# One modulated transformer layer with attention, gated linear attention and feed-forward

A Trainium2 kernel in Tile, and a series of changes to it. Each change is traced through the code, then its result is given.

The kernel runs one layer on 256 tokens plus 256 context tokens, in fp32 products built from a rounded `hi` part and a remainder `lo`. Weights stream through the `raw`, `whi` and `wlo` tiles; TensorE accumulates in PSUM banks of the tags `acc`, `main` (one slot) and `side` (three slots), and VectorE and ScalarE evacuate them. The first projections proceed in groups of contraction tiles, because the modulation columns `scale1` and `shift1` of the next group are still being computed beside them. Generators such as `gla_A` and `attend`, held in `beside`, are advanced between the matmuls of a block and drained after it. The scheduler derives semaphores and slot releases from the accesses, and `in_order`, `after` and `pe_seq` add ordering edges.

## The inputs

The reference program's inputs, by name, type and shape:

~~~text
x: float32 [1, 256, 2048]
c: float32 [1, 2048]
ctx: float32 [1, 256, 2048]
c_ctx: float32 [2048]
w_mod: float32 [1, 2048, 12288]
b_mod: float32 [1, 12288]
g_mix: float32 [1, 2048]
w_in: float32 [1, 2048, 13344]
q_norm: float32 [1, 128]
k_norm: float32 [1, 128]
attn_sink: float32 [1, 16]
w_gate_f: float32 [1, 16, 1024]
b_gate_f: float32 [1, 1024]
w_gate_b: float32 [1, 16, 1024]
b_gate_b: float32 [1, 1024]
gla_norm: float32 [1, 512]
w_attn_o: float32 [1, 2048, 2048]
w_gla_o: float32 [1, 2048, 2048]
w_out: float32 [1, 2048, 2048]
g_ffn: float32 [1, 2048]
w_up: float32 [1, 2048, 11264]
conv_w: float32 [1, 3, 11264]
conv_b: float32 [1, 11264]
w_down: float32 [1, 5632, 2048]
~~~

## The kernel

This version passes the check below. Parts that the changes do not touch are left out, as marked.

~~~python
from contextlib import ExitStack
import numpy as np
import concourse.bass as bass
import concourse.tile as tile
from concourse import mybir
F32 = mybir.dt.float32
F32R = mybir.dt.float32r
U8 = mybir.dt.uint8
AF = mybir.ActivationFunctionType
ALU = mybir.AluOpType
AX = mybir.AxisListType
PSUM = bass.MemoryType.PSUM
P = 128
D = 2048
T = 256
KT = D // P
HD = 128
GRID_W = 64
EPS = 1e-6
NEG = -3.0e38
QA, KA, VA, QB, KB, VB, RB = 0, 2048, 2560, 3072, 4096, 5120, 7168
LR, GA, GB = 9216, 9248, 11296
DFF = 5632
SCALE = HD ** -0.5
def layer_kernel(ctx, tc, A, out):
    nc = tc.nc
    V, S, G, PE = nc.vector, nc.scalar, nc.gpsimd, nc.tensor
    pool = lambda *a, **k: ctx.enter_context(tc.tile_pool(*a, **k))
# ... lines 29 to 40 left out
    def M(name, shape, dt=F32):
        return big.tile(shape, dt, name=name, tag="M")
    def W2(tag, name, shape, dt=F32):
        return f2.tile(shape, dt, name=name, tag=tag, bufs=F2_BUFS[tag])
    def bank(name, shape=(P, 512), side=False):
        return ps.tile(list(shape), F32, name=name, tag="side" if side else "main", bufs=3 if side else 1)
    def split(hi, lo, src):
        S.activation(hi, src, AF.Copy)
        return V.tensor_tensor(lo, src, hi.bitcast(F32), op=ALU.subtract).ins
    def in_order(*ins):
        for a, b in zip(ins, ins[1:]):
            tc.add_manual_dep(b, a.name, mybir.DependencyInfo(
                mybir.DependencyClass.NoSync, mybir.DependencyReason.DATA), reason="order")
    last, pin = [None], [None]
    opening = []
    def pe_seq(i):
        if opening and opening[0] is not i.ins:
            in_order(opening[0], i.ins)
            opening[:] = [i.ins]
        return i
    def mm(*a, **k):
        r = pe_seq(PE.matmul(*a, **k))
        last[0] = r.ins
        return r
    def after(i):
        if pin[0] is not None:
            tc.add_manual_dep(i.ins, pin[0].name, mybir.DependencyInfo(
                mybir.DependencyClass.NoSync, mybir.DependencyReason.DATA), reason="place among the products")
        return i
    def mm_b(*a, **k):
        return pe_seq(after(PE.matmul(*a, **k)))
    def turn_b(*a):
        return pe_seq(after(PE.transpose(*a)))
    chain = [None]
    def load(dst, src):
        d = nc.sync.dma_start(dst, src).ins
        if chain and chain[-1] is None:
            chain[:] = [d]
        elif chain:
            tc.add_manual_dep(d, chain[-1].name, mybir.DependencyInfo(
                mybir.DependencyClass.NoSync, mybir.DependencyReason.DATA), reason="order of loads")
            chain[:] = [d]
        return d
    ident = cst.tile([P, P], F32, name="ident")
# ... lines 85 to 87 left out
    crow = sm.tile([32, P], F32, name="crow", tag="t128", bufs=2)
    nc.scalar.dma_start(crow[0:16, :], A["c"][0].rearrange("(k p) -> k p", p=P))
    nc.scalar.dma_start(crow[16:32, :], A["c_ctx"].rearrange("(k p) -> k p", p=P))
    sel = cst.tile([P, 34], F32, name="sel")
    G.dma_start(sel, A["k_sel"])
    ones = cst.tile([P, P], F32, name="ones")
# ... lines 94 to 99 left out
    csd = dram.tile([KT, P], F32, name="csd")
# ... lines 101 to 105 left out
    def columns(name, parts, eng=G, put=None):
        rows = sm.tile([P, P], F32, name="rows", tag="t128", bufs=2)
        n = 0
        for ap in parts:
            k = ap.shape[0] // P
            eng.dma_start(rows[n:n + k, :], ap.rearrange("(k p) -> k p", p=P))
            n += k
        t = cst.tile([P, n], F32, name=name)
        def turn():
            pt = bank("pt_" + name, (P, P))
            turn_b(pt[:, :n], rows[:n, :], ident[:n, :n])
            V.tensor_copy(t, pt[:, :n])
        if put is None:
            turn()
        else:
            put(turn)
        return t
# ... lines 123 to 129 left out
    def defer(n, fn):
        later.append([n, fn])
    def flush():
        while later:
            later.pop(0)[1]()
    def aside():
        if beside:
            beside[2] += beside[1]
            while beside[2] >= 1.0:
                beside[2] -= 1.0
                next(beside[0], None)
    def midway():
        if beside:
            pin[0] = last[0]
            aside()
            pin[0] = None
# ... lines 146 to 159 left out
    def wload(src):
        n = src.shape[0] // P
        raw = wr.tile([P, 2, 512], F32, name="raw", tag="raw")
        load(raw[:, 0:n, :], src.rearrange("(c p) d -> p c d", p=P))
        return raw
    hold, last_lo = [], [None]
    early, hold_hi = [], []
    def wsplit(src):
        if early and isinstance(early[0], tuple):
            return early.pop(0)
        return wsplit_raw(early.pop(0) if early else wload(src), src.shape[0] // P)
    def wsplit_raw(raw, n=2):
        with tc.high_priority():
            hi = wh.tile([P, 2, 512], F32R, name="whi", tag="whi")
            lo = wh.tile([P, 2, 512], F32R, name="wlo", tag="wlo")
            j = S.activation(hi[:, 0:n, :], raw[:, 0:n, :], AF.Copy).ins
            i = V.tensor_tensor(lo[:, 0:n, :], raw[:, 0:n, :], hi[:, 0:n, :].bitcast(F32), op=ALU.subtract).ins
            before = hold.pop(0) if hold else None
            if before is not None:
                in_order(before, i)
            before = hold_hi.pop(0) if hold_hi else None
            if before is not None:
                in_order(before, j)
            last_lo[0] = i
        return hi, lo
    def proj_nat(w, r0, c0, kts, lhs, evac, by_tile=False, mid=None):
        banks = [acc.tile([P, 512], F32, name="acc", tag="acc") for _ in lhs]
        mms = []
        for k0 in kts[::2]:
            tick()
            nk = min(2, kts[-1] + 1 - k0)
            hi, lo = wsplit(w[r0 + k0 * P:r0 + (k0 + nk) * P, c0:c0 + 512])
            def part0(i):
                for k in range(nk):
                    kt = k0 + k
                    ahi, alo = lhs[i](kt)
                    mm(banks[i], ahi, hi[:, k, :], start=(kt == kts[0]), stop=False)
                    mms.append(mm(banks[i], alo, hi[:, k, :], start=False, stop=False).ins)
            def part1(i):
                for k in range(nk):
                    kt = k0 + k
                    mms.append(mm(banks[i], lhs[i](kt)[0], lo[:, k, :], start=False,
                                         stop=(kt == kts[-1])).ins)
            if by_tile and k0 + nk > kts[-1]:
                for i in range(len(lhs)):
                    if i == len(lhs) // 2:
                        midway()
                    part0(i)
                    part1(i)
                    if i:
                        in_order(end, mms[-4])
                    end = mms[-1]
            else:
                for part in (part0, part1):
                    for i in range(len(lhs)):
                        part(i)
                    if part is part0:
                        (mid or midway)()
        for i in range(len(lhs)):
            evac(i, banks[i])
    def proj_T(w, c0, kts, rhs, evac, mid=None):
        n = len(rhs)
        per = 2 // n
        banks = [acc.tile([P, 512], F32, name="acc", tag="acc") for _ in range(4 // per)]
        for k0 in kts[::2]:
            tick()
            nk = min(2, kts[-1] + 1 - k0)
            hi, lo = wsplit(w[k0 * P:(k0 + nk) * P, c0:c0 + 512])
            for part in range(2):
                if part:
                    (mid or midway)()
                for f in range(4):
                    for k in range(nk):
                        kt = k0 + k
                        w_ = (lo if part else hi)[:, k, f * P:(f + 1) * P]
                        for i, r in enumerate(rhs):
                            b = (f % per) if n == 1 else i
                            o = banks[f // per][:, b * T:(b + 1) * T]
                            ahi, alo = r(kt)
                            mm(o, w_, ahi, start=(kt == kts[0] and b == 0 and part == 0),
                                      stop=(kt == kts[-1] and part == 1), skip_group_check=True)
                            if part == 0:
                                mm(o, w_, alo, start=False, stop=False, skip_group_check=True)
        for i in range(len(banks)):
            evac(i, banks[i])
    def proj_pair(w, c0, kts, pair, banks, evac):
        for k0 in kts[::2]:
            tick()
# ... lines 248 to 253 left out
            for f in range(4):
                for k in range(nk):
                    mm(banks[f][:, 0:T], lo[:, k, f * P:(f + 1) * P], pair(k0 + k)[:, 0, :],
                              start=False, stop=(k0 + k == kts[-1]), skip_group_check=True)
        for f in range(4):
            evac(f, banks[f])
    ALL = list(range(KT))
    def mod_both(part, t0, n, dst, put=None):
        a = []
        c0, w = part * D + t0 * P, n * P
        nk = 16 // n
        def step(k0):
            if k0 == 0:
                a.append(bank(f"pm{part}_{t0}", (P, w), side=True))
            raw = M("mraw", [P, nk, w])
            load(raw, w_mod[k0 * P:(k0 + nk) * P, c0:c0 + w].rearrange("(c p) d -> p c d", p=P))
            for k in range(nk):
                kt = k0 + k
                q = 32 * (kt % 4)
                mm_b(a[0][q:q + 32, :], cS[:, kt, :], raw[:, k, :], start=(kt < 4), stop=(kt >= 12))
            if k0 == KT - nk:
                tr = W2("fb", "mtr", [P, n, 4, 32])
                V.transpose(tr.rearrange("p a b c -> p (a b c)"), a[0])
                a.append(tr)
                if put is not None:
                    put(end)
        def end():
            pc = bank(f"pcol{part}_{t0}", (32, n * 4, 2))
            mm_b(pc, sel[:, 0:32], a[1].rearrange("p a b c -> p (a b) c")[:, :, 0:2], start=True, stop=True)
            pv = pc.rearrange("p (a b) c -> p b c a", b=4)
            for b4 in range(4):
                V.tensor_copy(dst[32 * b4:32 * b4 + 32, :, t0:t0 + n], pv[:, b4, :, :])
            b0 = part * 16 + t0
            d = dst[:, :, t0:t0 + n]
            V.tensor_tensor(d, d, bmod[:, b0:b0 + n].unsqueeze(1).to_broadcast([P, 2, n]), op=ALU.add)
        steps = [lambda k0=k0: step(k0) for k0 in range(0, KT, nk)]
        return steps if put is not None else steps + [end]
    def mod_latent(parts, begin=None):
        seq = [(part, dst, h, j) for h in range(2) for part, dst in parts for j in range(KT)]
        raws, row = {}, []
        def get(i):
            if 0 <= i < len(seq) and i not in raws:
                part, _, h, j = seq[i]
                raws[i] = wr.tile([P, 2, 512], F32, name="raw", tag="raw").rearrange("p a b -> p (a b)")
                load(raws[i], A["w_modT"][part - 2, h, j])
        def half(h):
            row[:] = [f2.tile([P, 1024], F32, name="csrow", tag="mod", bufs=1)]
            load(row[0], csd[8 * h:8 * h + 8, :].rearrange("k p -> (k p)").partition_broadcast(P))
        def step(i):
            part, dst, h, j = seq[i]
            get(i)
            get(i + 1)
            d = dst[:, j:j + 1]
            b0 = part * 16 + j
            i0 = V.tensor_tensor_reduce(out=raws[i], in0=raws[i], in1=row[0], scale=1.0,
                                        scalar=d if h else bmod[:, b0:b0 + 1],
                                        op0=ALU.mult, op1=ALU.add, accum_out=d).ins
            if begin is not None and i == 0:
                in_order(begin, i0)
            in_order(last_lo[0], i0)
        n = len(seq) // 2
        idle_ = lambda: None
        return ([lambda: half(0), idle_] + [lambda i=i: step(i) for i in range(n)]
                + [lambda: half(1), idle_] + [lambda i=i: step(i) for i in range(n, 2 * n)])
    def rows_from_cols(name, col):
        pt = bank("pt_" + name, (KT, P), side=True)
        turn_b(pt, col, ident)
        row = sm.tile([KT, P], F32, name="row", tag="t128", bufs=2)
        S.activation(row, pt, AF.Copy)
        d = dram.tile([KT, P], F32, name="d" + name)
# ... lines 324 to 327 left out
    shift1 = cst.tile([P, 2, KT], F32, name="shift1")
    scale1 = cst.tile([P, 2, KT], F32, name="scale1")
    shift2 = cst.tile([P, KT], F32, name="shift2")
    scale2 = cst.tile([P, KT], F32, name="scale2")
    gcol1 = cst.tile([P, KT], F32, name="gcol1")
    gcol2 = cst.tile([P, KT], F32, name="gcol2")
    def rms_scale(ss, n, shape):
        v = sm.tile(shape, F32, name="msq", tag="msq")
        r = sm.tile(shape, F32, name="rstd", tag="rstd")
        t = sm.tile(shape, F32, name="newt", tag="newt")
        V.tensor_scalar(v, ss, 1.0 / n, EPS, op0=ALU.mult, op1=ALU.add)
        S.activation(r, v, AF.Ln)
        S.activation(r, r, AF.Exp, scale=-0.5)
        V.tensor_tensor(t, r, r, op=ALU.mult)
        V.tensor_tensor(t, t, v, op=ALU.mult)
        V.tensor_scalar(t, t, -0.5, 1.5, op0=ALU.mult, op1=ALU.add)
        V.tensor_tensor(r, r, t, op=ALU.mult)
        return r
# ... lines 346 to 352 left out
    def load_tokens(s):
        x = []
        for t in range(2):
            x_ = x00
            if s or t:
                x_ = M(f"x{s}{t}", [P, D])
                load(x_, A["ctx" if s else "x"][0][t * P:(t + 1) * P, :])
            x.append(x_)
        return x
    def square(eng, x_, t, ss):
        junk = (kbt, vb0)[t].rearrange("p a b -> p (a b)")
        if eng is S:
            return S.activation(junk, x_, AF.Square, accum_out=ss[:, t:t + 1]).ins
        return V.scalar_tensor_tensor(junk, x_, 1.0, x_, op0=ALU.mult, op1=ALU.mult,
                                      accum_out=ss[:, t:t + 1]).ins
# ... lines 368 to 382 left out
    def factors(ss):
        cols = rms_scale(ss, D, [P, 2])
        dgs = [sm.tile([P, P], F32, name="dg", tag="t128", bufs=2) for _ in range(2)]
        for t in range(2):
            V.tensor_scalar(dgs[t], ident, cols[:, t:t + 1], None, op0=ALU.mult)
        return dgs
    def factor_row(s, dgs):
        pr = bank("pr", (P, T), side=True)
        for t in range(2):
            pe_seq(PE.matmul(pr[:, t * P:(t + 1) * P], ones[:, 0:P], dgs[t], start=True, stop=True))
        r = W2("fa", f"rrow{s}", [P, T])
        S.activation(r, pr, AF.Copy)
        rrow1.append(r)
    def h_tok(s, t):
        return lambda kt: (hh[s][kt // 8][:, kt % 8, t * P:(t + 1) * P],
                           hl[s][kt // 8][:, kt % 8, t * P:(t + 1) * P])
    def h_all(s):
        return lambda kt: (hh[s][kt // 8][:, kt % 8, :], hl[s][kt // 8][:, kt % 8, :])
    h_x = [h_tok(0, 0), h_tok(0, 1)]
    h_xc = h_x + [h_tok(1, 0), h_tok(1, 1)]
    def affine_split(hi, lo, xk, row, scale, shift):
        a = V.scalar_tensor_tensor(xk, xk, scale, row, op0=ALU.mult, op1=ALU.mult)
        S.activation(hi, xk, AF.Identity, bias=shift)
        b = V.scalar_tensor_tensor(lo, xk, shift, hi.bitcast(F32), op0=ALU.add, op1=ALU.subtract)
        return a.ins, b.ins
    def affine_scale(s, t0, n):
        sc = scale1[:, s, t0:t0 + n]
        V.scalar_tensor_tensor(sc, sc, 1.0, gmix[:, t0:t0 + n], op0=ALU.add, op1=ALU.mult)
        for kt in range(t0, t0 + n):
            xk = xr[2 * s + kt // 8][:, kt % 8, :]
            V.scalar_tensor_tensor(xk, xk, scale1[:, s, kt:kt + 1], rrow1[s], op0=ALU.mult, op1=ALU.mult)
    def affine_shift(s, t0, n):
        for kt in range(t0, t0 + n):
            xk = xr[2 * s + kt // 8][:, kt % 8, :]
            sh = shift1[:, s, kt:kt + 1]
            hi, lo = hh[s][kt // 8][:, kt % 8, :], hl[s][kt // 8][:, kt % 8, :]
            j = S.activation(hi, xk, AF.Identity, bias=sh).ins
            i = V.scalar_tensor_tensor(lo, xk, sh, hi.bitcast(F32), op0=ALU.add, op1=ALU.subtract).ins
        return i, j
    def add_to(dst, first):
        def evac(i, b):
            if first:
                S.activation(dst(i), b, AF.Copy)
            else:
                V.tensor_tensor(dst(i), dst(i), b, op=ALU.add)
        return evac
    hh, hl = [[], []], [[], []]
    def more_h(half):
        for s in range(2):
            hh[s].append(M(f"h{s}{half}hi", [P, 8, T], F32R))
            hl[s].append(M(f"h{s}{half}lo", [P, 8, T], F32R))
    warm = acc.tile([P, 512], F32, name="warm", tag="acc")
    def idle(n):
        for _ in range(n):
            pe_seq(PE.transpose(warm[:, 0:P], ident, ident))
    x_t = load_tokens(0)
    sums = [sm.tile([P, 2], F32, name="ss0", tag="ss0", bufs=2) for _ in range(2)]
# ... lines 440 to 442 left out
    turn_tokens(0, 1, x_t[1])
    turn_c1[0]()
    (a0, a1, ea), (b0, b1, eb) = mods[0]
    a0()
# ... lines 447 to 455 left out
    idle(6)
    eb()
    idle(14)
    more_h(0)
    qb0 = [W2("fc", "qb0", [P, 512]) for _ in range(4)]
    kts = ALL[0:2]
    early.extend(wload(w_in[0:2 * P, QB + j * 512:QB + j * 512 + 512]) for j in range(2))
    x_t = load_tokens(1)
    raws = [wload(w_in[0:2 * P, c:c + 512]) for c in (KB, VB)]
    i, j = affine_shift(0, *groups[0])
    hold.append(i)
    hold_hi.extend([None, j])
    proj_T(w_in, QB, kts, [h_all(0)], add_to(lambda i: qb0[i], True))
    sq0 = square(S, x_t[0], 0, sums[1])
    sq1 = square(V, x_t[1], 1, sums[1])
    proj_T(w_in, QB + 512, kts, [h_all(0)], add_to(lambda i: qb0[2 + i], True))
    in_order(last_lo[0], sq1)
    hold_hi.append(sq0)
    hold.append(sq1)
# ... lines 475 to 485 left out
    def mid_k():
        ea()
        b0()
        for s in range(2):
            affine_scale(s, *groups[1])
    def mid_v():
        eb()
        hi.append(affine_shift(0, *groups[1])[1])
    def evac_v(i, b):
        if i < 2:
            V.tensor_copy(vb0[:, i, :], b)
        else:
            in_order(hi[0], S.activation(vb0[:, i, :], b, AF.Copy).ins)
    hi = []
    proj_T(w_in, KB, kts, [h_all(0), h_all(1)], add_to(lambda i: kbt[:, i, :], True), mid=mid_k)
    b1()
    early.extend(wload(w_in[2 * P:4 * P, c:c + 512]) for c in (QB, QB + 512, KB, VB))
    proj_nat(w_in, 0, VB, kts, h_xc, evac_v, mid=mid_v)
    affine_shift(1, *groups[1])
    for gi, (t0, n) in enumerate(groups):
        if gi == 0:
            continue
        kts = ALL[t0:t0 + n]
        flush()
        while bg_steps:
            bg_steps.pop(0)()
        flush()
        if gi + 1 < len(groups):
            bg_steps.extend(mods[gi + 1][0] + mods[gi + 1][1])
            ticks = 4 * ((n + 1) // 2)
            bg_rate[:] = [(1.4 if gi > 1 else 1.0) * len(bg_steps) / ticks + 0.01, 0.0]
        if t0 == 8:
            more_h(1)
        for s in range(2):
            if gi > 1:
                affine_scale(s, t0, n)
                affine_shift(s, t0, n)
            if s == 0:
                for j in range(2):
                    proj_T(w_in, QB + j * 512, kts, [h_all(0)], add_to(lambda i, j=j: qb0[2 * j + i], False))
        proj_T(w_in, KB, kts, [h_all(0), h_all(1)], add_to(lambda i: kbt[:, i, :], False))
        proj_nat(w_in, 0, VB, kts, h_xc, add_to(lambda i: vb0[:, i, :], False), mid=flush if gi == 1 else None)
        opening.clear()
    chain.clear()
    cw0 = columns("cw0", [A["conv_w"][0, 0], A["b_gate_f"][0], A["b_gate_b"][0]])
    nbg = cw0[:, 88:104]
    V.tensor_scalar(nbg, nbg, -1.0, None, op0=ALU.mult)
    lmask = cst.tile([P, 7, P], U8, name="lmask")
    lm = M("lm", [P, 7, P])
    G.dma_start(lm, A["k_lmask"])
    V.tensor_copy(lmask, lm)
    wtm = M("wtm", [P, 1024])
    for j in range(4):
        G.dma_start(wtm[32 * j:32 * j + 16, :], A["w_gate_f"][0])
        G.dma_start(wtm[32 * j + 16:32 * j + 32, :], A["w_gate_b"][0])
    wgl = M("wgl", [P, 2048], F32R)
    wg = wgl[:, 0:1024]
    lr = wgl[:, 1024:2048].rearrange("p (d t) -> p d t", d=2)
    S.activation(wg, wtm, AF.Copy)
    V.tensor_tensor(wg[64:P, :], wtm[64:P, :], wg[64:P, :].bitcast(F32), op=ALU.subtract)
    wlr = W2("fb", "wlr", [P, KT, 32])
    G.dma_start(wlr, w_in[:, LR:LR + 32].rearrange("(k p) d -> p k d", p=P))
    pl = bank("plr")
    for k4 in range(4):
        for s in range(2):
            for part in (hh, hl):
                for k in range(4):
                    kt = 4 * k4 + k
                    PE.matmul(pl[32 * k:32 * k + 32, s * T:(s + 1) * T], wlr[:, kt, :],
                              part[s][kt // 8][:, kt % 8, :].bitcast(F32),
                              start=(k4 == 0 and s == 0 and part is hh),
                              stop=(k4 == 3 and part is hl), skip_group_check=True)
    lrp = W2("fb", "lrp", [P, 512])
    S.activation(lrp, pl, AF.Copy)
    pl = bank("plr2")
    for j in range(4):
        PE.matmul(pl[32 * j:32 * j + 32, :], sel[:, 0:32], lrp, start=True, stop=True)
    for d in range(2):
        mk = sel[:, 32 + d:33 + d]
        S.activation(lr[:, d, :], pl, AF.Identity, scale=mk)
        for q in (32, 96):
            r = lr[q:q + 32, d, :]
            V.scalar_tensor_tensor(r, pl[q:q + 32, :], mk[q:q + 32, :], r.bitcast(F32),
                                   op0=ALU.mult, op1=ALU.subtract)
    ssg = sm.tile([P, 4, 2], F32, name="ssg", bufs=1)
    og = []
    def q_evac(half):
        def eq(i, b):
            S.activation(qbt[:, half * 4 + 2 * i:half * 4 + 2 * i + 2, :],
                         b.rearrange("p (f t) -> p f t", f=2), AF.Copy, scale=1.0 / 16)
        return eq
    def gla_A(h, kb, qb, res):
        k_ = kb[:, (h % 2) * 2:(h % 2) * 2 + 2, 0:T]
        kc = kb[:, (h % 2) * 2:(h % 2) * 2 + 2, T:2 * T]
        q_ = qb[:, 2 * h:2 * h + 2, :]
        R = M("segs", [P, 4, 2, T])
        PF, SB, SX, PX = (R[:, i] for i in range(4))
# ... lines 583 to 601 left out
        at = sm.tile([P, 2, P], F32, name="at", tag="at", bufs=1)
# ... lines 603 to 608 left out
        def halves(x, m):
            v = x.rearrange("p d (n two h) -> p (d n) two h", two=2, h=m)
            return v[:, :, 0, :], v[:, :, 1, :]
        def products(lv, q2, k2):
            pa = bank("pa", (P, 2, P), side=True)
            for t in range(2):
                tq = t if lv < 7 else 1 - t
                for dt in range(2):
                    mm_b(pa[:, t, :], k2[:, dt, t * P:(t + 1) * P],
                              q2[:, dt, tq * P:(tq + 1) * P], start=(dt == 0), stop=(dt == 1))
            if lv < 7:
                V.copy_predicated(at, lmask[:, lv:lv + 1, :].to_broadcast([P, 2, P]), pa)
            else:
                split(ats[0][:, 0], ats[0][:, 1], at)
                split(ats[1][:, 0], ats[1][:, 1], pa)
        ats = [W2("fc", "ats", [P, 2, 2, P], F32R) for _ in range(2)]
        for lv in range(8):
            m = 1 << lv
            n = T // m
            pfL, pfR = halves(PF, m)
# ... lines 629 to 636 left out
            k2 = k_
            if lv:
                k2 = W2("fa", "k2", [P, 2, T])
                kL, kR = halves(k2, m)
                S.activation(kL, sxL, AF.Exp, scale=-1.0 / 16)
                S.activation(kR, pxR, AF.Exp, scale=-1.0 / 16)
                V.tensor_tensor(k2, k2, k_, op=ALU.mult)
            if lv < 7:
                V.tensor_tensor(sxL, sxL, pfR[:, :, m - 1:m].to_broadcast([P, n, m]), op=ALU.add)
                V.tensor_tensor(pxR, pxR, sbL[:, :, 0:1].to_broadcast([P, n, m]), op=ALU.add)
            V.tensor_tensor(pfR, pfR, pfL[:, :, m - 1:m].to_broadcast([P, n, m]), op=ALU.add)
            V.tensor_tensor(sbL, sbL, sbR[:, :, 0:1].to_broadcast([P, n, m]), op=ALU.add)
            if lv == 1:
                yield
            if lv:
                products(lv - 1, *prev)
            prev = q2, k2
            yield
        products(7, *prev)
        q2 = W2("fa", "q2", [P, 2, T])
        q3 = W2("fa", "q3", [P, 2, T])
        for dst, e in ((q2, PF), (q3, SB)):
            S.activation(dst, e, AF.Exp, scale=-1.0 / 16)
# ... lines 660 to 662 left out
        tot = sm.tile([P, 2], F32, name="tot", tag="tot", bufs=2)
# ... lines 664 to 670 left out
        for dt in range(2):
            S.activation(kf[:, dt, :], kf[:, dt, :], AF.Exp, scale=1.0 / 16, bias=tot[:, dt:dt + 1])
        S.activation(kg, kg, AF.Exp, scale=-1.0 / 16)
        V.tensor_tensor(kf, kf, kc, op=ALU.mult)
        V.tensor_tensor(kg, kg, kc, op=ALU.mult)
        yield
        yield
        pa = bank("pa", (P, 2, T), side=True)
        for t in range(2):
            for i, (kk, qq) in enumerate(((kf, q2), (kg, q3))):
                for dt in range(2):
                    mm_b(pa[:, t, :], kk[:, dt, t * P:(t + 1) * P], qq[:, dt, :],
                              start=(i == 0 and dt == 0), stop=(i == 1 and dt == 1))
        atc = [W2("fc", "atc", [P, 2, T], F32R) for _ in range(2)]
        split(atc[0], atc[1], pa)
        res.extend((ats, atc))
    def gla_o(h, a, vh, vl):
        ats, atc = a
        if h % 2 == 0:
            og.append(M(f"og{h}", [P, 2, 2, 512]))
        for t in range(2):
            po = bank("po", side=True)
            n = 0
            for s in range(4):
                if s < 2:
                    i = 0 if s == t else 1
                    ah, al = ats[i][:, 0, s, :], ats[i][:, 1, s, :]
                else:
                    ah = atc[0][:, s - 2, t * P:(t + 1) * P]
                    al = atc[1][:, s - 2, t * P:(t + 1) * P]
                for x_, y_ in ((ah, vh), (ah, vl), (al, vh)):
                    mm_b(po, x_, y_[:, s, :], start=(n == 0), stop=(n == 11))
                    n += 1
            S.activation(og[h // 2][:, h % 2, t, :], po, AF.Copy)
            junk = W2("fb", "junk", [P, 512])
            S.activation(junk, po, AF.Square, accum_out=ssg[:, h, t:t + 1])
    def v_block(c0, name, by_tile=False):
        vh, vl = M(name + "h", [P, 4, 512], F32R), M(name + "l", [P, 4, 512], F32R)
        proj_nat(w_in, 0, c0, ALL, h_xc, lambda i, b: split(vh[:, i, :], vl[:, i, :], b),
                 by_tile=by_tile)
        return vh, vl
    bg_steps.extend(mod_latent(((3, shift2), (4, scale2), (2, gcol1))))
    bg_rate[:] = [0.3, 0.0]
    qbt = M("qb", [P, 8, T])
    for i in range(4):
        q_evac(i // 2)(i % 2, qb0[i])
    def with_gla(h, kb, block):
        res = []
        beside[:] = [gla_A(h, kb, qbt, res), 0.91, 0.0]
        v = block()
        for _ in beside[0]:
            pass
        beside.clear()
        return res, v
    def kb_block():
        kb = M("kb1", [P, 4, 512])
        proj_T(w_in, KB + 512, ALL, [h_all(0), h_all(1)], lambda i, b: S.activation(kb[:, i, :], b, AF.Copy))
        return kb
    a, kb1 = with_gla(0, kbt, kb_block)
    v = M("v0h", [P, 4, 512], F32R), M("v0l", [P, 4, 512], F32R)
    for i in range(4):
        split(v[0][:, i, :], v[1][:, i, :], vb0[:, i, :])
    gla_o(0, a, *v)
    for h in (1, 2, 3):
        a, v = with_gla(h, kb1 if h > 1 else kbt, lambda h=h: v_block(VB + h * 512, f"v{h}", h == 3))
        if h < 3:
            gla_o(h, a, *v)
    defer(1, lambda: gla_o(3, a, *v))
    att = M("att", [P, 2048])
    amask = att[:, 0:1024].rearrange("p (a b) -> p a b", a=2)
    rq = att[:, 1024:1536].rearrange("p (t c d) -> p t c d", t=2, c=2)
    rk = att[:, 1536:2048].rearrange("p (t c d) -> p t c d", t=2, c=2)
    G.dma_start(amask, A["k_amask"])
    rope = W2("fc", "rope", [P, 2, 2, P])
    G.dma_start(rope, A["k_rope"])
    norms = W2("fb", "norms", [P, 2, P])
    G.dma_start(norms[:, 0, :], A["q_norm"][0].partition_broadcast(P))
    G.dma_start(norms[:, 1, :], A["k_norm"][0].partition_broadcast(P))
    sink = cst.tile([P, 16], F32, name="sink")
    G.dma_start(sink, A["attn_sink"][0].partition_broadcast(P))
    for i, r in enumerate((rq, rk)):
        for t in range(2):
# ... lines 753 to 756 left out
    def norm_rope(b, r, t, tag):
        y = W2(tag, "y", [P, 4, P])
        S.activation(y, b.rearrange("p (h d) -> p h d", h=4), AF.Copy)
        sq = W2("fc", "sq", [P, 512])
        S.activation(sq, y.rearrange("p h d -> p (h d)"), AF.Square)
        s4 = sm.tile([P, 4], F32, name="s4", tag="s4")
# ... lines 763 to 765 left out
        z = sq.rearrange("p (h d) -> p h d", h=4)
        if r is None:
            V.tensor_tensor(z, y, norms[:, 1:2, :].to_broadcast([P, 4, P]), op=ALU.mult)
            return z
# ... lines 770 to 775 left out
    kTh, kTl = M("kTh", [P, 4, 512], F32R), M("kTl", [P, 4, 512], F32R)
    def ka_evac(i, b):
        z = norm_rope(b, rk if i < 2 else None, i % 2, "fa")
        def turn():
            pt = bank("ptk", (P, 4, P))
            for h in range(4):
                turn_b(pt[:, h, :], z[:, h, :], ident)
            split(kTh[:, :, i * P:(i + 1) * P], kTl[:, :, i * P:(i + 1) * P], pt)
        defer(2 + i, turn)
    bg_rate[0] = 1.6
    proj_nat(w_in, 0, KA, ALL, h_xc, ka_evac, by_tile=True)
    vah, val = v_block(VA, "va", True)
    glan = att[:, 1536:2048]
    G.dma_start(glan, A["gla_norm"][0].partition_broadcast(P))
    oh, ol = [], []
    def qa_block(g):
        qT = M("qT", [P, 2, 4, T], F32R)
        def evac(t, b):
            z = norm_rope(b, rq, t, "fc")
            def turn():
                pt = bank("ptq", (P, 4, P))
                for h in range(4):
                    turn_b(pt[:, h, :], z[:, h, :], ident)
                split(qT[:, 0, :, t * P:(t + 1) * P], qT[:, 1, :, t * P:(t + 1) * P], pt)
            defer(2 + t, turn)
        proj_nat(w_in, 0, QA + g * 512, ALL, h_x, evac)
        return qT
    def attend(g, qT):
# ... lines 804 to 806 left out
        for t in range(2):
            mx = sm.tile([P, 4], F32, name="mx", tag="mx")
            es = sm.tile([P, 4], F32, name="es", tag="es")
            ds_ = sm.tile([P, 4], F32, name="ds", tag="ds")
            sc = []
            for h in range(4):
                qh, ql = (qT[:, i, h, t * P:(t + 1) * P] for i in range(2))
                pS = bank("pS", side=True)
                mm_b(pS, qh, kTh[:, g, :], start=True, stop=False)
                mm_b(pS, qh, kTl[:, g, :], start=False, stop=False)
                mm_b(pS, ql, kTh[:, g, :], start=False, stop=True)
                s_ = W2("fa", "s", [P, 512])
# ... lines 819 to 836 left out
            for k in range(4):
                pt = bank("ptp", (P, 4, P), side=True)
                for h in range(4):
                    turn_b(pt[:, h, :], sc[h][:, k * P:(k + 1) * P], ident)
                th = W2("fb", "pth", [P, 512], F32R)
                tl = W2("fb", "ptl", [P, 512], F32R)
                pf = pt.rearrange("p a b -> p (a b)")
                split(th, tl, pf)
                vk_h, vk_l = vah[:, k, g * P:(g + 1) * P], val[:, k, g * P:(g + 1) * P]
                mm_b(po, vk_h, th, start=(k == 0), stop=False)
                mm_b(po, vk_h, tl, start=False, stop=False)
                mm_b(po, vk_l, th, start=False, stop=(k == 3))
                if k in (1, 3):
                    yield
            q4 = slice((g % 2) * 4, (g % 2) * 4 + 4)
            split(oh[g // 2][:, q4, t * P:(t + 1) * P], ol[g // 2][:, q4, t * P:(t + 1) * P],
                  po.rearrange("p (a b) -> p a b", a=4))
    bg_rate[0] = 0.0
    qTs = qa_block(0)
    m1 = [[W2("fc", "m1", [P, 512]) for _ in range(2)]]
    def ga_block():
        proj_nat(w_in, 0, GA, ALL, h_x, lambda t, b: S.activation(m1[0][t], b, AF.Copy))
    for g in range(4):
        beside[:] = [attend(g, qTs), 0.7, -2.9]
        qTs = qa_block(g + 1) if g < 3 else ga_block()
        for _ in beside[0]:
            pass
        beside.clear()
    bg_rate[0] = 0.52
    rg = rms_scale(ssg, 512, [P, 4, 2])
    gh = [M(f"gh{i}", [P, 8, T], F32R) for i in range(2)]
    gl = [M(f"gl{i}", [P, 8, T], F32R) for i in range(2)]
    def to_T(src, hi, lo, j, t):
        pt = bank("pto", (P, 4, P), side=True)
        for k in range(4):
            turn_b(pt[:, k, :], src[:, k * P:(k + 1) * P], ident)
        q4 = slice((j % 2) * 4, (j % 2) * 4 + 4)
        split(hi[j // 2][:, q4, t * P:(t + 1) * P], lo[j // 2][:, q4, t * P:(t + 1) * P], pt)
    for j in range(4):
        def rb_evac(t, b, j=j):
            o_ = og[j // 2][:, j % 2, t, :]
            s_ = W2("fc", "sr", [P, 512])
            S.activation(s_, b, AF.Silu)
            V.scalar_tensor_tensor(o_, o_, rg[:, j, t:t + 1], glan, op0=ALU.mult, op1=ALU.mult)
            V.tensor_tensor(s_, s_, o_, op=ALU.mult)
            defer(4 + t, lambda: to_T(s_, gh, gl, j, t))
        proj_nat(w_in, 0, RB + j * 512, ALL, h_x, rb_evac)
    def tok(hi, lo, t):
        return lambda kt: (hi[kt // 8][:, kt % 8, t * P:(t + 1) * P],
                           lo[kt // 8][:, kt % 8, t * P:(t + 1) * P])
    sig = []
    mh = [M(f"mh{i}", [P, 8, T], F32R) for i in range(2)]
    ml = [M(f"ml{i}", [P, 8, T], F32R) for i in range(2)]
    cw1 = columns("cw1", [A["conv_w"][0, 1]], put=lambda fn: defer(6, fn))
    cw2 = columns("cw2", [A["conv_w"][0, 2]], put=lambda fn: defer(6, fn))
    more = []
    defer(12, lambda: more.append(columns("cb", [A["conv_b"][0]], put=lambda fn: defer(6, fn))))
    for j in range(4):
        if j:
# ... lines 896 to 899 left out
        def at_evac(t, b, a1=a1, j=j):
            if j == 0:
                S.activation(a1[t], a1[t], AF.Sigmoid)
            V.tensor_tensor(a1[t], b, a1[t], op=ALU.mult)
# ... lines 904 to 906 left out
        def mg_evac(t, b, j=j, a1=a1, a2=a2):
            V.tensor_tensor(a2[t], b, a2[t], op=ALU.mult)
            V.tensor_tensor(a2[t], a2[t], a1[t], op=ALU.add)
            defer(3 + t, lambda: to_T(a2[t], mh, ml, j, t))
# ... lines 911 to 922 left out
    ub = sm.tile([P, 4], F32, name="ub", bufs=1)
    def shifted(f, h):
        raw = wr.tile([P, 2, 512], F32, name="raw", tag="raw").rearrange("p a b -> p (a b)")
        load(raw, A["w_upT"][f, h])
        i = V.tensor_tensor_reduce(out=raw, in0=raw, in1=srow[0][:, h * 1024:h * 1024 + 1024], scale=1.0,
                                   scalar=ub[:, f:f + 1] if h else 0.0,
                                   op0=ALU.mult, op1=ALU.add, accum_out=ub[:, f:f + 1]).ins
        in_order(last_lo[0], i)
# ... lines 931 to 933 left out
    ss1 = sm.tile([P, 2, 4], F32, name="ss1", bufs=1)
    added, turned = [], []
    s1 = sm.tile([P, 2], F32, name="s1", bufs=1)
    def first_sums():
        V.tensor_reduce(s1, ss1[:, :, 0:3], op=ALU.add, axis=AX.X)
        V.tensor_scalar(s1, s1, 1.0 / D, EPS, op0=ALU.mult, op1=ALU.add)
# ... lines 940 to 967 left out
    fac = sm.tile([P, 2, 4], F32, name="fac", bufs=1)
    rrow = W2("fb", "rrow", [P, T])
    small, dgs = [], []
    for t in range(2):
# ... lines 972 to 978 left out
        dg = sm.tile([P, P], F32, name="dg", tag="t128", bufs=2)
# ... lines 980 to 983 left out
    def second_norm():
        pr = bank("pr2", (P, T), side=True)
        for t in range(2):
            mm_b(pr[:, t * P:(t + 1) * P], ones[:, 0:P], dgs[t], start=True, stop=True)
        S.activation(rrow, pr, AF.Copy)
        for kt in range(KT):
            affine_split(h2[kt // 4][:, kt % 4, 0, :], h2[kt // 4][:, kt % 4, 1, :], x1T[kt // 8][:, kt % 8, :],
                         rrow, scale2[:, kt:kt + 1], shift2[:, kt:kt + 1])
# ... lines 992 to 994 left out
    def up_banks(side):
        if side == 0:
            return [acc.tile([P, 512], F32, name="acc", tag="acc") for _ in range(4)]
        return [bank("accs", side=(f > 0)) for f in range(4)]
    cb, = more
    w_up, w_down = A["w_up"][0], A["w_down"][0]
    for half, blocks in enumerate((range(0, 6), range(6, 11))):
# ... lines 1002 to 1004 left out
        for i, j in enumerate(blocks):
            u = [[W2("fc", "u", [P, 2, T]) for _ in range(2)] for _ in range(2)]
            def up_evac(f, b, side, j=j, u=u, i=i, ah=ah, al=al):
                p_ = f // 2
                uu = u[side][p_]
# ... lines 1010 to 1053 left out
def _consts():
    p = np.arange(P)
    ident = np.eye(P, dtype=np.float32)
    sel = np.zeros((P, 34), np.float32)
    sel[p, p % 32] = 1.0
    sel[:, 32] = p % 32 < 16
    sel[:, 33] = p % 32 >= 16
    lmask = np.zeros((P, 7, P), np.float32)
    for lv in range(7):
        lmask[:, lv, :] = ((p[:, None] >> lv) ^ (p[None, :] >> lv)) == 1
    amask = np.zeros((P, 2, 512), np.float32)
    amask[:, 0, P:2 * P] = np.where(p[None, :] <= p[:, None], 0.0, NEG)
    amask[:, 1, 0:P] = np.where(p[None, :] >= p[:, None], 0.0, NEG)
    t = np.arange(T)
    n_freq = HD // 4
    inv = (np.float32(10000.0) ** (-np.arange(n_freq, dtype=np.float32) / np.float32(n_freq))).astype(np.float32)
    row = (t // GRID_W).astype(np.float32)
    col = (t % GRID_W).astype(np.float32)
    ang = np.concatenate([row[:, None] * inv, col[:, None] * inv], axis=1).astype(np.float32)
    c, s = np.cos(ang), np.sin(ang)
    tab = np.stack([np.concatenate([c, c], 1), np.concatenate([-s, s], 1)], axis=1).astype(np.float32)
    rope = np.ascontiguousarray(tab.reshape(2, P, 2, P).transpose(1, 0, 2, 3))
    return {"k_ident": ident, "k_sel": sel, "k_lmask": lmask,
            "k_amask": amask, "k_rope": rope}
_INS = ["x", "c", "ctx", "c_ctx", "w_mod", "b_mod", "g_mix", "w_in", "q_norm", "k_norm", "attn_sink",
        "w_gate_f", "b_gate_f", "w_gate_b", "b_gate_b", "gla_norm", "w_attn_o", "w_gla_o", "w_out",
        "g_ffn", "w_up", "conv_w", "conv_b", "w_down"]
def kernel(**inputs):
    import concourse.bacc as bacc
    from concourse.bass_utils import run_bass_kernel_spmd
    nc = bacc.Bacc("TRN2", target_bir_lowering=False, num_devices=1,
                   dynamic_dma_scratch_size=4096)
    arrays, aps = {}, {}
    data = {n: np.asarray(inputs[n]) for n in _INS}
    w_mod = np.asarray(data["w_mod"])
    data["w_modT"] = w_mod[0, :, 2 * D:].T.reshape(4, KT, P, 2, 1024).transpose(0, 3, 1, 2, 4)
    data["w_mod"] = w_mod[:, :, :2 * D]
    data["w_upT"] = data["w_up"][0, :, 0:512].T.reshape(4, P, 2, 1024).transpose(0, 2, 1, 3)
    data.update(_consts())
    for name, v in data.items():
        a = np.ascontiguousarray(v)
        arrays[f"in_{name}"] = a
        aps[name] = nc.dram_tensor(f"in_{name}", a.shape, mybir.dt.from_np(a.dtype), kind="ExternalInput").ap()
    out = nc.dram_tensor("out_0", (1, T, D), F32, kind="ExternalOutput").ap()
    with tile.TileContext(nc) as tc:
        with ExitStack() as ctx:
            layer_kernel(ctx, tc, aps, out)
    r = run_bass_kernel_spmd(nc, [arrays], core_ids=[0])
    return r.results[0]["out_0"]
~~~

## The check

Each version is built for the chip and then run in the instruction-level simulator with its race detector on. The run must end, and the outputs must be finite and agree with the reference within bounds. A version can fail by a data race (a PSUM bank conflict among them), a semaphore race, a deadlock, NaN or inf, wrong values, a read of memory that it has not written, or a refusal by the build. The simulator fills memory that was never written with NaN and refuses most reads of bytes that still belong to an earlier tile. Tile gives a tile its slot at its first write; tiles of one tag take their slots in the order in which the code first writes them, while other ready work may be reordered; a deadlock over slots is found when the kernel is built.

## Change 1, to the kernel above

~~~diff
--- before.py
+++ after.py
@@ -202,8 +202,6 @@
                                          stop=(kt == kts[-1])).ins)
             if by_tile and k0 + nk > kts[-1]:
                 for i in range(len(lhs)):
-                    if i == len(lhs) // 2:
-                        midway()
                     part0(i)
                     part1(i)
                     if i:
@@ -646,8 +644,6 @@
                 V.tensor_tensor(pxR, pxR, sbL[:, :, 0:1].to_broadcast([P, n, m]), op=ALU.add)
             V.tensor_tensor(pfR, pfR, pfL[:, :, m - 1:m].to_broadcast([P, n, m]), op=ALU.add)
             V.tensor_tensor(sbL, sbL, sbR[:, :, 0:1].to_broadcast([P, n, m]), op=ALU.add)
-            if lv == 1:
-                yield
             if lv:
                 products(lv - 1, *prev)
             prev = q2, k2
@@ -704,10 +700,9 @@
             S.activation(og[h // 2][:, h % 2, t, :], po, AF.Copy)
             junk = W2("fb", "junk", [P, 512])
             S.activation(junk, po, AF.Square, accum_out=ssg[:, h, t:t + 1])
-    def v_block(c0, name, by_tile=False):
+    def v_block(c0, name):
         vh, vl = M(name + "h", [P, 4, 512], F32R), M(name + "l", [P, 4, 512], F32R)
-        proj_nat(w_in, 0, c0, ALL, h_xc, lambda i, b: split(vh[:, i, :], vl[:, i, :], b),
-                 by_tile=by_tile)
+        proj_nat(w_in, 0, c0, ALL, h_xc, lambda i, b: split(vh[:, i, :], vl[:, i, :], b))
         return vh, vl
     bg_steps.extend(mod_latent(((3, shift2), (4, scale2), (2, gcol1))))
     bg_rate[:] = [0.3, 0.0]
@@ -732,7 +727,7 @@
         split(v[0][:, i, :], v[1][:, i, :], vb0[:, i, :])
     gla_o(0, a, *v)
     for h in (1, 2, 3):
-        a, v = with_gla(h, kb1 if h > 1 else kbt, lambda h=h: v_block(VB + h * 512, f"v{h}", h == 3))
+        a, v = with_gla(h, kb1 if h > 1 else kbt, lambda h=h: v_block(VB + h * 512, f"v{h}"))
         if h < 3:
             gla_o(h, a, *v)
     defer(1, lambda: gla_o(3, a, *v))
@@ -783,10 +778,8 @@
             split(kTh[:, :, i * P:(i + 1) * P], kTl[:, :, i * P:(i + 1) * P], pt)
         defer(2 + i, turn)
     bg_rate[0] = 1.6
-    proj_nat(w_in, 0, KA, ALL, h_xc, ka_evac, by_tile=True)
-    vah, val = v_block(VA, "va", True)
-    glan = att[:, 1536:2048]
-    G.dma_start(glan, A["gla_norm"][0].partition_broadcast(P))
+    proj_nat(w_in, 0, KA, ALL, h_xc, ka_evac)
+    vah, val = v_block(VA, "va")
     oh, ol = [], []
     def qa_block(g):
         qT = M("qT", [P, 2, 4, T], F32R)
@@ -863,6 +856,8 @@
             pass
         beside.clear()
     bg_rate[0] = 0.52
+    glan = W2("fb", "glan", [P, 512])
+    G.dma_start(glan, A["gla_norm"][0].partition_broadcast(P))
     rg = rms_scale(ssg, 512, [P, 4, 2])
     gh = [M(f"gh{i}", [P, 8, T], F32R) for i in range(2)]
     gl = [M(f"gl{i}", [P, 8, T], F32R) for i in range(2)]
~~~

The change drops the tile-by-tile last step of `proj_nat` from the `KA` and `v_block` calls, removes one `yield` from `gla_A`, and loads `glan` after the attention loop into its own `fb` tile instead of a slice of `att`. Two things are to be checked: whether `glan` keeps its `fb` slot until the last `rb_evac` reads it, and whether each `prev` tile outlives `products(lv - 1, *prev)`.

`glan` is first written by `G.dma_start(glan, A["gla_norm"][0].partition_broadcast(P))`, after the loop over `g` has drained every `attend`. The readers of `norms`, `pth` and `ptl` stand earlier in the code, so the `fb` slot it takes depends on nothing later. Its readers are the eight `rb_evac` calls, `j` 0 to 3 and `t` 0 to 1, and a slot returns only after every accessor. `rb_evac` takes `fc`, `to_T` takes `side`, and the `mod_latent` steps take `raw` and `mod`; none of them asks for an `fb` slot.

At `lv` 1, `prev` holds level 0's `q2` and, by `k2 = k_`, a slice of `kb`. From `lv` 2 on, the code already went from building `k2` to `products(lv - 1, *prev)` without a pause. Level 1 now does the same, with one `k2` tile fewer alive. The matmuls in `products` are accessors, so each `prev` tile outlives them. `for _ in beside[0]` drains what the block leaves.

The `KA` and `v_block` calls take the `else` branch, where each bank starts at `kts[0]` and stops at `kts[-1]`.

Verdict: it passes the check.

Result: the version passed the check.

## Change 2, on top of change 1

~~~diff
--- before.py
+++ after.py
@@ -460,6 +460,16 @@
     early.extend(wload(w_in[0:2 * P, QB + j * 512:QB + j * 512 + 512]) for j in range(2))
     x_t = load_tokens(1)
     raws = [wload(w_in[0:2 * P, c:c + 512]) for c in (KB, VB)]
+    wlr = W2("fb", "wlr", [P, KT, 32])
+    load(wlr.rearrange("p k d -> p (k d)"), A["k_wlr"])
+    pl = bank("plr")
+    def low_rank(kts):
+        for kt in kts:
+            q = 32 * (kt % 4)
+            for s in range(2):
+                pe_seq(PE.matmul(pl[q:q + 32, s * T:(s + 1) * T], wlr[:, kt, :],
+                                 xr[2 * s + kt // 8][:, kt % 8, :], start=(kt < 4 and s == 0),
+                                 stop=(kt >= 12), skip_group_check=True))
     i, j = affine_shift(0, *groups[0])
     hold.append(i)
     hold_hi.extend([None, j])
@@ -500,6 +510,7 @@
     early.extend(wload(w_in[2 * P:4 * P, c:c + 512]) for c in (QB, QB + 512, KB, VB))
     proj_nat(w_in, 0, VB, kts, h_xc, evac_v, mid=mid_v)
     affine_shift(1, *groups[1])
+    low_rank(kts)
     for gi, (t0, n) in enumerate(groups):
         if gi == 0:
             continue
@@ -523,11 +534,11 @@
                     proj_T(w_in, QB + j * 512, kts, [h_all(0)], add_to(lambda i, j=j: qb0[2 * j + i], False))
         proj_T(w_in, KB, kts, [h_all(0), h_all(1)], add_to(lambda i: kbt[:, i, :], False))
         proj_nat(w_in, 0, VB, kts, h_xc, add_to(lambda i: vb0[:, i, :], False), mid=flush if gi == 1 else None)
+        low_rank(kts)
         opening.clear()
     chain.clear()
-    cw0 = columns("cw0", [A["conv_w"][0, 0], A["b_gate_f"][0], A["b_gate_b"][0]])
+    cw0 = columns("cw0", [A["conv_w"][0, 0], A["b_gate_f"][0], A["b_gate_b"][0]], put=turn_c1.append)
     nbg = cw0[:, 88:104]
-    V.tensor_scalar(nbg, nbg, -1.0, None, op0=ALU.mult)
     lmask = cst.tile([P, 7, P], U8, name="lmask")
     lm = M("lm", [P, 7, P])
     G.dma_start(lm, A["k_lmask"])
@@ -541,20 +552,17 @@
     lr = wgl[:, 1024:2048].rearrange("p (d t) -> p d t", d=2)
     S.activation(wg, wtm, AF.Copy)
     V.tensor_tensor(wg[64:P, :], wtm[64:P, :], wg[64:P, :].bitcast(F32), op=ALU.subtract)
-    wlr = W2("fb", "wlr", [P, KT, 32])
-    G.dma_start(wlr, w_in[:, LR:LR + 32].rearrange("(k p) d -> p k d", p=P))
-    pl = bank("plr")
-    for k4 in range(4):
-        for s in range(2):
-            for part in (hh, hl):
-                for k in range(4):
-                    kt = 4 * k4 + k
-                    PE.matmul(pl[32 * k:32 * k + 32, s * T:(s + 1) * T], wlr[:, kt, :],
-                              part[s][kt // 8][:, kt % 8, :].bitcast(F32),
-                              start=(k4 == 0 and s == 0 and part is hh),
-                              stop=(k4 == 3 and part is hl), skip_group_check=True)
+    pb = bank("plb", (P, 2), side=True)
+    for kt in ALL:
+        q = 32 * (kt % 4)
+        PE.matmul(pb[q:q + 32, :], wlr[:, kt, :], shift1[:, :, kt], start=(kt < 4), stop=(kt >= 12))
+    pbs = sm.tile([P, 2], F32, name="pbs", bufs=1)
+    S.activation(pbs, pb, AF.Copy)
     lrp = W2("fb", "lrp", [P, 512])
-    S.activation(lrp, pl, AF.Copy)
+    for s in range(2):
+        S.activation(lrp[:, s * T:(s + 1) * T], pl[:, s * T:(s + 1) * T], AF.Identity, bias=pbs[:, s:s + 1])
+    turn_c1[1]()
+    V.tensor_scalar(nbg, nbg, -1.0, None, op0=ALU.mult)
     pl = bank("plr2")
     for j in range(4):
         PE.matmul(pl[32 * j:32 * j + 32, :], sel[:, 0:32], lrp, start=True, stop=True)
@@ -711,7 +719,7 @@
         q_evac(i // 2)(i % 2, qb0[i])
     def with_gla(h, kb, block):
         res = []
-        beside[:] = [gla_A(h, kb, qbt, res), 0.91, 0.0]
+        beside[:] = [gla_A(h, kb, qbt, res), 0.85, 0.0]
         v = block()
         for _ in beside[0]:
             pass
@@ -1084,6 +1092,7 @@
     data["w_modT"] = w_mod[0, :, 2 * D:].T.reshape(4, KT, P, 2, 1024).transpose(0, 3, 1, 2, 4)
     data["w_mod"] = w_mod[:, :, :2 * D]
     data["w_upT"] = data["w_up"][0, :, 0:512].T.reshape(4, P, 2, 1024).transpose(0, 2, 1, 3)
+    data["k_wlr"] = data["w_in"][0, :, LR:LR + 32].reshape(KT, P, 32).transpose(1, 0, 2).reshape(P, KT * 32)
     data.update(_consts())
     for name, v in data.items():
         a = np.ascontiguousarray(v)
~~~

The change accumulates the low-rank product from `xr` group by group in `low_rank`, adds the shift's share through `pb`, loads `wlr` early from `k_wlr`, and defers the turn of `cw0`. Two things are to be checked: whether `xr` holds the scaled, unshifted values at each `low_rank` call, and whether no other `main` tile needs its slot between the first and last access of `pl`.

`affine_scale` rewrites `xk` in place with `scale1` and `rrow1`; `affine_shift` only reads `xk` and writes `hi` and `lo`. Each `low_rank(kts)` stands after its group's scaling and projections, and no printed line puts the shift into `xr`. The first place holds.

`bank` gives `main` one slot. `pl` is first written by the `low_rank(kts)` before the loop, for `ALL[0:2]`, and last read by the activations into `lrp` after the loop. In trip `gi` 1, `bg_steps.extend(mods[gi + 1][0] + mods[gi + 1][1])` queues the third group's modulation, of which `while bg_steps:` runs whatever is left before that group starts. Its `end` calls `bank(f"pcol{part}_{t0}", (32, n * 4, 2))`, also on `main`, and its first write comes after that of `pl`.

So `pcol` waits for the slot of `pl`. That slot needs the `lrp` activations, which need the third group's `low_rank`, which reads `xr` after `affine_scale(s, t0, n)`. That scaling reads `scale1` columns which `end` copies out of `pcol`. One slot, held by `pl`, closes the circle, and the build finds a deadlock.

Verdict: it deadlocks.

Result: the version deadlocked.

~~~text
DeadlockException: Deadlock detected!
Tile csrow_7484 (needed by I-7485, InstDMACopy from kernel.py::76) is waiting for a slot of tag 'mod' of pool 'f2' (bufs=1); all of that tag's slots are held by csrow_2386.
Tile rows_7537 (needed by I-7538, InstDMACopy from kernel.py::111) is waiting for a slot of tag 't128' of pool 'sm' (bufs=2); all of that tag's slots are held by rows_2058, rows_7534.
Tile pcol1_4_743 (needed by I-744, InstMatmult from kernel.py::71) is waiting for a slot of tag 'main' of pool 'ps' (bufs=1); all of that tag's slots are held by plr_321.
[cut]
~~~

## Change 3, on top of change 1

~~~diff
--- before.py
+++ after.py
@@ -276,7 +276,7 @@
                 if put is not None:
                     put(end)
         def end():
-            pc = bank(f"pcol{part}_{t0}", (32, n * 4, 2))
+            pc = bank(f"pcol{part}_{t0}", (32, n * 4, 2), side=True)
             mm_b(pc, sel[:, 0:32], a[1].rearrange("p a b c -> p (a b) c")[:, :, 0:2], start=True, stop=True)
             pv = pc.rearrange("p (a b) c -> p b c a", b=4)
             for b4 in range(4):
@@ -460,6 +460,16 @@
     early.extend(wload(w_in[0:2 * P, QB + j * 512:QB + j * 512 + 512]) for j in range(2))
     x_t = load_tokens(1)
     raws = [wload(w_in[0:2 * P, c:c + 512]) for c in (KB, VB)]
+    wlr = W2("fb", "wlr", [P, KT, 32])
+    load(wlr.rearrange("p k d -> p (k d)"), A["k_wlr"])
+    pl = bank("plr")
+    def low_rank(kts):
+        for kt in kts:
+            q = 32 * (kt % 4)
+            for s in range(2):
+                pe_seq(PE.matmul(pl[q:q + 32, s * T:(s + 1) * T], wlr[:, kt, :],
+                                 xr[2 * s + kt // 8][:, kt % 8, :], start=(kt < 4 and s == 0),
+                                 stop=(kt >= 12), skip_group_check=True))
     i, j = affine_shift(0, *groups[0])
     hold.append(i)
     hold_hi.extend([None, j])
@@ -500,6 +510,7 @@
     early.extend(wload(w_in[2 * P:4 * P, c:c + 512]) for c in (QB, QB + 512, KB, VB))
     proj_nat(w_in, 0, VB, kts, h_xc, evac_v, mid=mid_v)
     affine_shift(1, *groups[1])
+    low_rank(kts)
     for gi, (t0, n) in enumerate(groups):
         if gi == 0:
             continue
@@ -523,11 +534,11 @@
                     proj_T(w_in, QB + j * 512, kts, [h_all(0)], add_to(lambda i, j=j: qb0[2 * j + i], False))
         proj_T(w_in, KB, kts, [h_all(0), h_all(1)], add_to(lambda i: kbt[:, i, :], False))
         proj_nat(w_in, 0, VB, kts, h_xc, add_to(lambda i: vb0[:, i, :], False), mid=flush if gi == 1 else None)
+        low_rank(kts)
         opening.clear()
     chain.clear()
-    cw0 = columns("cw0", [A["conv_w"][0, 0], A["b_gate_f"][0], A["b_gate_b"][0]])
+    cw0 = columns("cw0", [A["conv_w"][0, 0], A["b_gate_f"][0], A["b_gate_b"][0]], put=turn_c1.append)
     nbg = cw0[:, 88:104]
-    V.tensor_scalar(nbg, nbg, -1.0, None, op0=ALU.mult)
     lmask = cst.tile([P, 7, P], U8, name="lmask")
     lm = M("lm", [P, 7, P])
     G.dma_start(lm, A["k_lmask"])
@@ -541,20 +552,17 @@
     lr = wgl[:, 1024:2048].rearrange("p (d t) -> p d t", d=2)
     S.activation(wg, wtm, AF.Copy)
     V.tensor_tensor(wg[64:P, :], wtm[64:P, :], wg[64:P, :].bitcast(F32), op=ALU.subtract)
-    wlr = W2("fb", "wlr", [P, KT, 32])
-    G.dma_start(wlr, w_in[:, LR:LR + 32].rearrange("(k p) d -> p k d", p=P))
-    pl = bank("plr")
-    for k4 in range(4):
-        for s in range(2):
-            for part in (hh, hl):
-                for k in range(4):
-                    kt = 4 * k4 + k
-                    PE.matmul(pl[32 * k:32 * k + 32, s * T:(s + 1) * T], wlr[:, kt, :],
-                              part[s][kt // 8][:, kt % 8, :].bitcast(F32),
-                              start=(k4 == 0 and s == 0 and part is hh),
-                              stop=(k4 == 3 and part is hl), skip_group_check=True)
+    pb = bank("plb", (P, 2), side=True)
+    for kt in ALL:
+        q = 32 * (kt % 4)
+        PE.matmul(pb[q:q + 32, :], wlr[:, kt, :], shift1[:, :, kt], start=(kt < 4), stop=(kt >= 12))
+    pbs = sm.tile([P, 2], F32, name="pbs", bufs=1)
+    S.activation(pbs, pb, AF.Copy)
     lrp = W2("fb", "lrp", [P, 512])
-    S.activation(lrp, pl, AF.Copy)
+    for s in range(2):
+        S.activation(lrp[:, s * T:(s + 1) * T], pl[:, s * T:(s + 1) * T], AF.Identity, bias=pbs[:, s:s + 1])
+    turn_c1[1]()
+    V.tensor_scalar(nbg, nbg, -1.0, None, op0=ALU.mult)
     pl = bank("plr2")
     for j in range(4):
         PE.matmul(pl[32 * j:32 * j + 32, :], sel[:, 0:32], lrp, start=True, stop=True)
@@ -711,7 +719,7 @@
         q_evac(i // 2)(i % 2, qb0[i])
     def with_gla(h, kb, block):
         res = []
-        beside[:] = [gla_A(h, kb, qbt, res), 0.91, 0.0]
+        beside[:] = [gla_A(h, kb, qbt, res), 0.85, 0.0]
         v = block()
         for _ in beside[0]:
             pass
@@ -1084,6 +1092,7 @@
     data["w_modT"] = w_mod[0, :, 2 * D:].T.reshape(4, KT, P, 2, 1024).transpose(0, 3, 1, 2, 4)
     data["w_mod"] = w_mod[:, :, :2 * D]
     data["w_upT"] = data["w_up"][0, :, 0:512].T.reshape(4, P, 2, 1024).transpose(0, 2, 1, 3)
+    data["k_wlr"] = data["w_in"][0, :, LR:LR + 32].reshape(KT, P, 32).transpose(1, 0, 2).reshape(P, KT * 32)
     data.update(_consts())
     for name, v in data.items():
         a = np.ascontiguousarray(v)
~~~

The change accumulates the low-rank product from `xr` during the groups, adds the shift's share through `pb`, loads `wlr` early, defers the turn of `cw0`, and moves `pcol` to `side`. Two things are to be checked: whether `pl` alone holds the `main` slot until `lrp` is written, and whether `wlr` and every `mtr` find `fb` slots in the order of their first writes.

`main` has one slot. `pl` is first written by the `low_rank(kts)` before the loop and last read by the two activations into `lrp`. Between them `pcol` and `plb` are on `side`, and the turn of `cw0`, whose bank is on `main`, waits for `turn_c1[1]()` after `lrp`; `plr2` also comes after `lrp`. On `side`, each `pcol` is read by the copies in `end` and `pb` by the activation into `pbs`; neither needs `pl`, so their slots come back. Within `pl`, each quadrant's first matmul has `kt < 4` and `s == 0`. The Trainium skill's page "PSUM — Partial Sum Buffer" states that such a start clears the bits of that bank and quadrant only, so the `s == 1` columns are then overwritten and later `kt` add up. `pb` supplies the shift's product as the bias.

`attend` reads `th` after `tl` was written while both are in use, so `fb` has at least two slots. `wlr` keeps one from its `load` to the `pb` matmuls. Each `mtr` needs one, from `V.transpose` to the single matmul in `end`, and that matmul waits neither for a later `mtr` nor for the release of `wlr`. `lrp` is written after `wlr`'s last reader. `cS` also holds an `fb` slot until the last `mod_both` matmul that reads it, and `F2_BUFS` gives `fb` four slots, so every request is met.

Verdict: it passes the check.

Result: the version passed the check.
